# A change to a kernel

A Trainium2 kernel in raw Bass. Each change is traced through the code before it is run; then its result is given, and at the end why.

## The inputs

From the reference program:

~~~python
D_MODEL = 1024
BATCH = 1
SEQ = 512
DEPTH = 4
N_MIXERS = 4
EPS = 1e-6
D_FF = 2816
FFN_CONV = 3
D_RNN = 1280
LRU_BLOCKS = 10
LRU_BLK = D_RNN // LRU_BLOCKS
LRU_CONV = 4
LRU_C = 8.0
D_INNER = 2 * D_MODEL
SSD_HEAD_DIM = 64
SSD_HEADS = D_INNER // SSD_HEAD_DIM
SSD_GROUPS = 4
SSD_HPG = SSD_HEADS // SSD_GROUPS
SSD_STATE = 128
SSD_CONV = 4
SSD_CHUNK = 128
SSD_GN = SSD_GROUPS * SSD_STATE
SSD_CONV_DIM = D_INNER + 2 * SSD_GN
SSD_IN = D_INNER + SSD_CONV_DIM + SSD_HEADS
SWA_HEAD_DIM = 64
SWA_Q_HEADS = D_MODEL // SWA_HEAD_DIM
SWA_KV_HEADS = 4
SWA_GQA = SWA_Q_HEADS // SWA_KV_HEADS
SWA_IN = (SWA_Q_HEADS + 2 * SWA_KV_HEADS) * SWA_HEAD_DIM
WINDOW = 128
SWA_BLOCK = 128
ROPE_THETA = 500000.0
ROT_DIM = SWA_HEAD_DIM // 4
HGRN_EXPAND = 128
HGRN_HEADS = D_MODEL // HGRN_EXPAND
HGRN_DK = HGRN_EXPAND
HGRN_DV = D_MODEL // HGRN_HEADS
HGRN_FD = HGRN_HEADS * HGRN_DK
HGRN_IN = 2 * HGRN_FD + 2 * D_MODEL
HGRN_CHUNK = 64
N_LRU = (DEPTH + 3) // 4
~~~

The reference program's inputs, by name, type and shape:

~~~text
x: float32 [1, 512, 1024]
mix_norm: float32 [4, 1024]
ffn_norm: float32 [4, 1024]
ffn_w_up: float32 [4, 1024, 5632]
ffn_conv_w: float32 [4, 3, 5632]
ffn_conv_b: float32 [4, 5632]
ffn_w_down: float32 [4, 2816, 1024]
lru_w_in: float32 [1, 1024, 2560]
lru_conv_w: float32 [1, 4, 1280]
lru_conv_b: float32 [1, 1280]
lru_w_gate: float32 [1, 10, 128, 256]
lru_b_gate: float32 [1, 10, 256]
lru_lambda: float32 [1, 1280]
lru_w_out: float32 [1, 1280, 1024]
ssd_w_in: float32 [1, 1024, 5152]
ssd_conv_w: float32 [1, 4, 3072]
ssd_conv_b: float32 [1, 3072]
ssd_dt_bias: float32 [1, 32]
ssd_a_log: float32 [1, 32]
ssd_d: float32 [1, 32]
ssd_norm: float32 [1, 2048]
ssd_w_out: float32 [1, 2048, 1024]
swa_w_in: float32 [1, 1024, 1536]
swa_q_norm: float32 [1, 64]
swa_k_norm: float32 [1, 64]
swa_sinks: float32 [1, 16]
swa_w_out: float32 [1, 1024, 1024]
hgrn_w_in: float32 [1, 1024, 4096]
hgrn_norm: float32 [1, 128]
hgrn_w_out: float32 [1, 1024, 1024]
hgrn_lower_bounds: float32 [4, 1024]
~~~

## The kernel

This version passes the check below. Parts that the changes do not touch are left out, as marked.

~~~python
from contextlib import ExitStack
import numpy as np
import concourse.bass as bass
from concourse import mybir
ALU = mybir.AluOpType
ACT = mybir.ActivationFunctionType
AX = mybir.AxisListType
F32 = mybir.dt.float32
BF16 = mybir.dt.bfloat16
F32R = mybir.dt.float32r
I32 = mybir.dt.int32
P = 128
S = 512
D = 1024
DT = D // P
DEPTH = 4
EPS = 1e-6
FF_T = 2816 // P
LRU_T = 1280 // P
LRU_C = 8.0
SSD_T = 2048 // P
SSD_G = 4
SSD_TG = SSD_T // SSD_G
SSD_R = 8
NC = S // P
SWA_Q = 16
HG_H = 8
RING = 4
PANEL = DT * P
PIECE = 2 * P
FIRST = 2
SHIFT = 512.0
LOG_EXP = "natural_log_exp_and_others"
TANH_SILU = "silu_and_others"
def parts(bounds):
    return list(zip(bounds, bounds[1:]))
OUT_PARTS = {"lru_out": parts((0, 8)), "ssd_out": parts((0, 8, 16)), "swa_out": parts((0, 8)),
             "hgrn_out": parts((0, 8))}
OUT_PARTS.update({f"dn{l}": parts((0, 8, 15, 22)) for l in range(DEPTH)})
OUT_K = {job: bounds[-1][1] for job, bounds in OUT_PARTS.items()}
OUT_K["lru_out"] = LRU_T
TAIL = LRU_T - 8
OUT_EARLY = {"lru_out": 4, "ssd_out": 4, "swa_out": 3, "hgrn_out": 4, **{f"dn{l}": 2 for l in range(DEPTH)}}
def out_panel(job, o, part):
    early, n = OUT_EARLY[job], len(OUT_PARTS[job])
    return part * early + o if o < early else n * o + part
def out_words(job):
    words = {out_panel(job, o, i): (k1 - k0) * P for o in range(DT) for i, (k0, k1) in enumerate(OUT_PARTS[job])}
    return [words[i] for i in range(len(words))]
MIXER_IN = (("lru", 2 * LRU_T), ("ssd", 1 + 10 * SSD_G), ("swa", 12), ("hgrn", 4 * HG_H))
ORDER = []
for _l, (_name, _count) in enumerate(MIXER_IN):
    ORDER += [(f"{_name}_in", [PANEL] * _count), (f"{_name}_out", out_words(f"{_name}_out"))]
    ORDER += [(f"up{_l}", [PANEL] * (2 * FF_T)), (f"dn{_l}", out_words(f"dn{_l}"))]
PANELS = [(name, i, words) for name, sizes in ORDER for i, words in enumerate(sizes)]
JOBS = [(name, len(sizes), PANEL) for name, sizes in ORDER if name.endswith(("_in", "_out"))]
PARAMS = {}
def _columns():
    at = 0
    for name, n in [("eps", 1), ("eps_shifted", 1), ("eps_sum", 1), ("mix_norm", DEPTH * DT),
                    ("lru_lambda", LRU_T), ("ffn_norm", DEPTH * DT),
                    ("ffn_conv_w", DEPTH * 3 * 2 * FF_T), ("ffn_conv_b", DEPTH * 2 * FF_T),
                    ("lru_conv_w", 4 * LRU_T), ("lru_conv_b", LRU_T), ("lru_b_gate", 2 * LRU_T),
                    ("ssd_conv_w", 4 * 24), ("ssd_conv_b", 24), ("ssd_dt_bias", 1), ("ssd_a_log", 1),
                    ("ssd_d", SSD_T), ("ssd_norm", SSD_T),
                    ("swa_q_norm", 1), ("swa_k_norm", 1), ("swa_q_partner", 1),
                    ("swa_k_partner", 1), ("swa_sinks", SWA_Q),
                    ("hgrn_norm", 1), ("hgrn_lower_bounds", DEPTH * HG_H)]:
        PARAMS[name] = (at, n)
        at += n
    return at
NPARAM = _columns()
CONSTS = {}
def _constants():
    at = 0
    for name, n in [("mean", P), ("ident", P)]:
        CONSTS[name] = (at, n)
        at += n
    return at
NCONST = _constants()
# ... lines 81 to 86 stand in the diff
        self._ctx = ctx
        self._at = (nc.sbuf_base + 31) // 32 * 32
        sb = self.sb
        self.x = sb("x_resid", [P, DT, S])
        self.w = sb("w_panel", [P, RING, PANEL])
        self.w1 = sb("w_big", [P, RING, PANEL], F32R)
        self.w2 = sb("w_rest", [P, RING, PANEL], BF16)
        self.x1 = sb("x_big", [P, DT, S], F32R)
        self.x2 = sb("x_rest", [P, DT, S], BF16)
        self.rstd = sb("rstd", [P, S])
        self.factor = sb("inner_factor", [P, S])
        at = self._at
        self.sq = sb("x_sq", [P, 2, S])
        self.sqsum = sb("x_sqsum", [P, S])
        after, self._at = self._at, at
        self.sq_parts = sb("x_sq_parts", [P, 2, S], F32R)
        self.sq_high = sb("x_sq_high", [P, S], F32R)
        self._at = after
        self.par = sb("params", [P, NPARAM])
        self.shifted_gain = sb("shifted_gain", [P, 2 * DEPTH * DT])
        self.con = sb("consts", [P, NCONST])
        self.mean = sb("mean_big", [P, P], F32R)
        base = self._at
        self.y1 = sb("y_big", [P, SSD_T, S], F32R)
        self.y2 = sb("y_rest", [P, SSD_T, S], BF16)
        self.arena_at = self._at
        self.arena = sb("arena", [P, (SBUF_END - self._at) // 4])
        self._at = base
        self.y = sb("y_plain", [P, SSD_T, S])
        self._at = base
        self.g1 = sb("g_big", [P, FF_T, S], F32R)
        self.g2 = sb("g_rest", [P, FF_T, S], BF16)
        self.ffn_raw = sb("ffn_raw", [P, 2, 2, S + 2])
        self.ffn_silu = sb("ffn_silu_out", [P, 2, S])
        self.ps = ctx.enter_context(nc.psum_tensor("psum", [P, 8, S], F32))
        self._sems = {}
        self.rounded, self.pads = 0, 0
        self.panel0, self.tile0, self.bank0, self.count, p, t, bank = {}, {}, {}, {}, 0, 0, 0
        for name, sizes in ORDER:
            tiles = DT if name in OUT_PARTS else len(sizes)
            self.panel0[name], self.tile0[name], self.bank0[name] = p, t, bank
            self.count[name] = len(sizes)
            p, t, bank = p + len(sizes), t + tiles, (bank + tiles) % 4
    def sb(self, name, shape, dt=F32):
        size = int(np.prod(shape[1:])) * (2 if dt == BF16 else 4)
        at = self._at
        self._at = (at + size + 31) // 32 * 32
        return self.nc.alloc_sbuf_tensor_at(name, shape, dt, offset=at)
    def s(self, name):
        if name not in self._sems:
            self._sems[name] = self._ctx.enter_context(self.nc.semaphore(name))
        return self._sems[name]
    def p(self, name, i=0):
        a, n = PARAMS[name]
        assert i < n if isinstance(i, int) else True
        return self.par[:, bass.ds(i + a, 1)]
    def c(self, name, lo=0, hi=None):
        a, n = CONSTS[name]
        return self.con[:, a + lo:a + (n if hi is None else hi)]
    def slot(self, job, i):
        return (self.panel0[job] + i) % RING
    def bank(self, job, i):
        return (self.bank0[job] + i) % 4
    def free(self, job, i):
        g = self.tile0[job] + i
        return g + 1
    def evicted(self, job, i):
        return 4 + self.tile0[job] + i + 1
    def rounds(self, n):
        return n + 1 + FIRST
    def split(self, job, i):
        return self.panel0[job] + i + 1
    def used(self, job, i):
        return self.panel0[job] + i + 1
def weights_sync(sp, k, n):
    job, i, words = PANELS[n]
    if n >= RING:
        sp.wait_ge(k.s("panel_split"), n - RING + 1)
    if n == RING:
        sp.wait_ge(k.s("first_rest"), FIRST)
    sp.dma_start(k.w[:, n % RING, 0:words], k.dram[job][i][:, 0:words]).then_inc(k.s(f"panel_landed{n % RING}"), 16)
def round_until(act, k, last):
    while k.rounded <= min(last, len(PANELS) - 1):
        n = k.rounded
        slot, words = n % RING, PANELS[n][2]
        if n >= RING:
            act.wait_ge(k.s("panel_used"), n - RING + 1)
        act.wait_ge(k.s(f"panel_landed{slot}"), 16 * (n // RING + 1))
        act.activation(k.w1[:, slot, 0:words], k.w[:, slot, 0:words], ACT.Copy, scale=(SHIFT - 1) / SHIFT
                       ).then_inc(k.s("panel_big"), 1)
        k.rounded += 1
def round_ahead(act, k, job, i):
    round_until(act, k, k.panel0[job] + i + RING)
POOL_ROUNDS = 2 * LRU_T - 1 + RING
def weights_gpsimd(pool, k, n, between=None):
# ... lines 182 to 197 left out
    rest.then_inc(k.s("panel_split"), 1)
# ... lines 199 to 203 left out
def first_rest(eng, k, n, half):
    eng.wait_ge(k.s("panel_big"), FIRST * half + n + 1)
    size = PANEL // 2 if n > half else PIECE
    for at in range(half * PANEL // 2, (half + 1) * PANEL // 2, size):
        a = slice(at, at + size)
        rest = eng.tensor_tensor(k.w2[:, n, a], k.w[:, n, a], k.w1[:, n, a].bitcast(F32), ALU.subtract)
    rest.then_inc(k.s("panel_split" if half else "first_rest"), 1)
def in_big(pe, k, job, i, k0=0, k1=DT, m=P, fresh=None, bank=None):
    slot = k.slot(job, i)
    out = k.ps[0:m, k.bank(job, i) if bank is None else bank, :]
    for q in range(k0, k1):
        if fresh is not None:
            pe.wait_ge(k.s("x_hi"), DT * fresh + q + 1)
        pe.matmul(out, k.w1[:, slot, q * m:(q + 1) * m], k.x1[:, q, :], start=q == 0, stop=False)
def in_rest(pe, k, job, i, k0=0, k1=DT, m=P, fresh=None, bank=None):
    slot = k.slot(job, i)
    out = k.ps[0:m, k.bank(job, i) if bank is None else bank, :]
    for q in range(k0, k1):
        if fresh is not None:
            pe.wait_ge(k.s("x_split"), DT * fresh + q + 1)
        mm = pe.matmul(out, k.w2[:, slot, q * m:(q + 1) * m], k.x2[:, q, :], start=False, stop=q == DT - 1)
    if k1 == DT:
        mm.then_inc(k.s("panel_used"), 1)
def in_tile(pe, k, job, i, k0=0, k1=DT, m=P, fresh=None, bank=None):
    in_big(pe, k, job, i, k0, k1, m, fresh, bank)
    pe.wait_ge(k.s("panel_split"), k.split(job, i))
    in_rest(pe, k, job, i, k0, k1, m, fresh, bank)
def in_begin(pe, k, job, i):
    pe.wait_ge(k.s("panel_big"), k.rounds(k.panel0[job] + i))
    pe.wait_ge(k.s("banks_free"), k.free(job, i))
def out_steps(pe, k, job, o, k0, k1, y1, y2):
    out, kt = k.ps[:, k.bank(job, o), :], OUT_K[job]
    taken = [(out_panel(job, o, part), p0, p1, max(k0, p0), min(k1, p1))
             for part, (p0, p1) in enumerate(OUT_PARTS[job]) if max(k0, p0) < min(k1, p1)]
    tail = job == "lru_out" and k1 > 8
    for panel, p0, p1, lo, hi in taken:
        slot = k.slot(job, panel)
        if lo == p0:
            pe.wait_ge(k.s("panel_big"), k.rounds(k.panel0[job] + panel))
        if lo == 0:
            pe.wait_ge(k.s("banks_free"), k.free(job, o))
        for q in range(lo, hi):
            pe.matmul(out, k.w1[:, slot, (q - p0) * P:(q - p0 + 1) * P], y1[:, q, :], start=q == 0, stop=False)
    if tail:
        lru_tail_big(pe, k, o, y1)
    for panel, p0, p1, lo, hi in taken:
        slot = k.slot(job, panel)
        if lo == p0:
            pe.wait_ge(k.s("panel_split"), k.split(job, panel))
        for q in range(lo, hi):
            mm = pe.matmul(out, k.w2[:, slot, (q - p0) * P:(q - p0 + 1) * P], y2[:, q, :],
                           start=False, stop=q == kt - 1)
        if hi == p1:
            mm.then_inc(k.s("panel_used"), 1)
    if tail:
        lru_tail_rest(pe, k, o, y2)
def lru_tail_big(pe, k, o, y1):
    b, out = LruBuffers(k), k.ps[:, k.bank("lru_out", o), :]
    pe.wait_ge(k.s("lru_tail_split"), o + 1)
    for q in range(TAIL):
        pe.matmul(out, b.tail1[:, o, q * P:(q + 1) * P], y1[:, 8 + q, :], start=False, stop=False)
def lru_tail_rest(pe, k, o, y2):
    b, out = LruBuffers(k), k.ps[:, k.bank("lru_out", o), :]
    for q in range(TAIL):
        mm = pe.matmul(out, b.tail2[:, o, q * P:(q + 1) * P], y2[:, 8 + q, :], start=False, stop=q == TAIL - 1)
    mm.then_inc(k.s("lru_out_done"), 1)
def lru_tail_gpsimd(pool, k, o):
    b = LruBuffers(k)
    pool.wait_ge(k.s("lru_tail_landed"), 16)
    pool.tensor_scalar(b.tail1[:, o, :], b.tail[:, o, :], (SHIFT - 1) / SHIFT, 1.0, ALU.mult, ALU.mult
                       ).then_inc(k.s("lru_tail_big"), 1)
    pool.wait_ge(k.s("lru_tail_big"), o + 1)
    pool.tensor_tensor(b.tail2[:, o, :], b.tail[:, o, :], b.tail1[:, o, :].bitcast(F32), ALU.subtract
                       ).then_inc(k.s("lru_tail_split"), 1)
def gain(k, c, o, n=1):
    a = PARAMS["ffn_norm" if c % 2 else "mix_norm"][0] + DT * (c // 2) + o
    return k.par[:, a:a + n]
def out_tensor(pe, k, job, ready, begun):
    kt = OUT_K[job]
    pe.wait_ge(k.s(ready), kt)
# ... lines 284 to 294 stand in the diff
    if o >= 3:
        act.wait_ge(k.s("sq_summed"), (DT - 1) * c + o - 2)
    act.activation(k.sq[:, o % 2, :] if o else k.ps[:, 7, :], k.x[:, o, :], ACT.Square
                   ).then_inc(k.s("x_squared"), 1)
def residual_scalar(act, k, c, job):
    n = len(OUT_PARTS[job])
    for o in range(DT):
        last = out_panel(job, o, n - 1)
        if n > 1 or o == DT - 1:
            round_ahead(act, k, job, last - 1 if n > 1 else last - 2)
        act.wait_ge(k.s("banks_free"), k.evicted(job, o))
        if o < DT - 2:
            round_ahead(act, k, job, last)
        scaled_x(act, k, c, o)
        if o < DT - 2:
            square_x(act, k, c, o)
    square_x(act, k, c, DT - 2)
    square_x(act, k, c, DT - 1)
    round_ahead(act, k, job, last)
def first_scalar(act, k):
    b = LruBuffers(k)
    act.preload_act_table_set(LOG_EXP)
    softplus_scalar(act, k, "lru_softplus", b.t3, b.t1, 3)
    act.wait_ge(k.s("gains_landed"), 16)
    first_round(act, k, 0, 0)
# ... lines 320 to 334 stand in the diff
    for o in POOL_SQUARES:
        pool.wait_ge(k.s(f"x{o}_landed"), 16)
        if o >= 3:
            pool.wait_ge(k.s("sq_summed"), o - 2)
        for half in range(2):
            at = slice(half * PIECE, (half + 1) * PIECE)
            sq = pool.tensor_tensor(k.sq[:, o % 2, at], k.x[:, o, at], k.x[:, o, at], ALU.mult)
        sq.then_inc(k.s("x_squared_pool"), 1)
        if o in (2, 3):
            first_rest(pool, k, o - 2, 1)
def x_squared(c, o):
    return DT * c + o + 1 - len(POOL_SQUARES) if c or o > 1 else 1
def sum_squares(dve, k, c, o):
    if o == 0:
        return
    if c == 0 and o in POOL_SQUARES:
        dve.wait_ge(k.s("x_squared_pool"), o)
    else:
        dve.wait_ge(k.s("x_squared"), x_squared(c, o))
    if o > 1:
        dve.wait_ge(k.s("sq_summed"), (DT - 1) * c + o - 1)
    dve.tensor_tensor(k.ps[:, 7, :] if o < DT - 1 else k.sqsum[:, :], k.sq[:, o % 2, :], k.ps[:, 7, :], ALU.add
                      ).then_inc(k.s("sq_summed"), 1)
def part_squares(dve, k, c):
    dve.wait_ge(k.s("sq_summed"), (DT - 1) * (c + 1))
    dve.tensor_copy(k.sq_parts[:, 0, :], k.sqsum[:, :]).then_inc(k.s("sq_parted"), 1)
    dve.wait_ge(k.s("sq_parted"), c + (HG_PARTED if c == 2 * DEPTH - 1 else 0))
    dve.tensor_tensor(k.sq_parts[:, 1, :], k.sqsum[:, :], k.sq_parts[:, 0, :].bitcast(F32), ALU.subtract
# ... lines 363 to 369 stand in the diff
    gains = gain(k, c, 0, n * DT).rearrange("p (l o) -> p l o", o=DT)
    shifted = k.shifted_gain[:, :].rearrange("p (l s o) -> p l s o", s=2, o=DT)[:, c // 2:c // 2 + n, c % 2]
    dve.tensor_scalar(shifted, gains, 1 / SHIFT, None, ALU.mult).then_inc(k.s("gains_shifted"), 1)
def first_vector(dve, k):
    b = LruBuffers(k)
    dve.wait_ge(k.s("gains_landed"), 16)
    shift_gain(dve, k, 0)
    softplus = Chain(dve, k, "lru_softplus")
    softplus(dve.tensor_scalar(b.nlam, k.par[:, PARAMS["lru_lambda"][0]:PARAMS["lru_lambda"][0] + LRU_T], -1.0, None,
# ... lines 379 to 398 stand in the diff
        add_to_residual(dve, k, job, o)
        if c is None:
            continue
        if o and ahead:
            split_x(dve, k, c, o - 1)
            if o < DT - 1:
                sum_squares(dve, k, c, o - 1)
        elif not ahead and o < DT - 1:
            split_x(dve, k, c, o)
            if o < DT - 2:
                sum_squares(dve, k, c, o)
    if c is not None:
        split_x(dve, k, c, DT - 1)
        sum_squares(dve, k, c, DT - 2)
        sum_squares(dve, k, c, DT - 1)
        if c % 2:
            part_squares(dve, k, c)
def add_to_residual(dve, k, job, o):
    if job == "lru_out":
        dve.wait_ge(k.s("lru_out_done"), o + 1)
    else:
        dve.wait_ge(k.s("panel_used"), k.used(job, out_panel(job, o, len(OUT_PARTS[job]) - 1)))
    x = k.x[:, o, :]
    dve.scalar_tensor_tensor(x, k.ps[:, k.bank(job, o), :], SHIFT, x, ALU.mult, ALU.add
                             ).then_inc(k.s("banks_free"), 1)
def inverse_root(act, k, out, mean, name, n, shift=1.0):
    act.activation(out, mean, ACT.Ln, bias=k.p("eps" if shift == 1.0 else "eps_shifted"), scale=shift ** -2
                   ).then_inc(k.s(name + "_log"), 1)
    act.wait_ge(k.s(name + "_log"), n)
    act.activation(out, out, ACT.Exp, scale=-0.5).then_inc(k.s(name), 1)
def norm_scalar(act, k, c):
    if c in (1, 2, 4, 6):
        act.preload_act_table_set(LOG_EXP)
    act.wait_ge(k.s("norm_summed"), c + 1)
    inverse_root(act, k, k.rstd[:, :], k.ps[:, 4, :], "rstd", c + 1, SHIFT)
def pad(dve, k, out):
    k.pads += 1
    dve.memset(out, 0.0).then_inc(k.s("padded"), 1)
    dve.wait_ge(k.s("padded"), k.pads)
def norm_vector(dve, k, c):
    dve.wait_ge(k.s("rstd"), c + 1)
def mean_scale(features):
    return float(np.sqrt(D / features))
def norm_tensor(pe, k, c):
    if c == 0:
        pe.wait_ge(k.s("params_landed"), 32)
    pe.wait_ge(k.s("sq_summed"), (DT - 1) * (c + 1))
    pe.matmul(k.ps[:, 4, :], k.c("mean"), k.sqsum[:, :], start=True, stop=True
              ).then_inc(k.s("norm_summed"), 1)
def norm_in_parts(pe, k, l):
    parted = 2 * l + (HG_PARTED if l == DEPTH - 1 else 0)
    pe.wait_ge(k.s("sq_parted"), parted + 1)
    pe.matmul(k.ps[:, 4, :], k.mean[:, :], k.sq_parts[:, 0, :], start=True, stop=False)
    pe.wait_ge(k.s("sq_parted"), parted + 2)
    pe.matmul(k.ps[:, 4, :], k.mean[:, :], k.sq_parts[:, 1, :], start=False, stop=True
              ).then_inc(k.s("norm_summed"), 1)
class Chain:
    def __init__(self, eng, k, name, n=0):
        self.eng, self.k, self.name, self.n = eng, k, name, n
    def __call__(self, ins):
        self.n += 1
        ins.then_inc(self.k.s(self.name), 1)
        self.eng.wait_ge(self.k.s(self.name), self.n)
class Arena:
    def __init__(self, k, at=0):
        self.k, self.at = k, at
    def take(self, *shape, dt=F32):
        n = int(np.prod(shape))
        words = n if dt != BF16 else (n + 1) // 2
# ... lines 468 to 481 left out
def ffn_tensor(pe, k, l):
    job = f"up{l}"
    for i in range(2):
        in_begin(pe, k, job, i)
        in_tile(pe, k, job, i, fresh=None if i else 2 * l + 1)
    norm_in_parts(pe, k, l)
    for first in range(2, 2 * FF_T, 2):
        for i in (first, first + 1):
            in_begin(pe, k, job, i)
            in_big(pe, k, job, i)
        for i in (first, first + 1):
            pe.wait_ge(k.s("panel_split"), k.split(job, i))
            in_rest(pe, k, job, i)
    job, early = f"dn{l}", OUT_EARLY[f"dn{l}"]
# ... lines 496 to 501 left out
def ffn_scalar(act, k, l):
    n, job = FF_T * l, f"up{l}"
# ... lines 504 to 528 left out
    if l == DEPTH - 1:
        round_until(act, k, len(PANELS) - 1)
# ... lines 531 to 535 left out
        job, i = f"up{l}", up_panel(j, half)
# ... lines 537 to 549 left out
        taps(j, 0, out, "ffn_lin_biased", "ffn_lin_tapped")
        dve.wait_ge(k.s("ffn_lin_tapped"), 2 * (n + j + 1))
        dve.wait_ge(k.s("ffn_silu"), n + j + 1)
        dve.tensor_tensor(out, out, k.ffn_silu[:, j % 2, :], ALU.mult).then_inc(k.s("ffn_gated"), 1)
    def rest(j):
        dve.wait_ge(k.s("ffn_hi"), n + j + 1)
        dve.scalar_tensor_tensor(k.g2[:, j, :], k.g1[:, j, :].bitcast(F32), 1 - SHIFT, k.ps[:, lin_bank(j), :],
                                 ALU.mult, ALU.add).then_inc(k.s("g_split"), 1)
    for j in range(FF_T):
        evict(j, 1)
        if j:
            gate(j - 1)
        evict(j, 0)
        taps(j, 1, k.ps[:, 4, :], "ffn_gate_biased", "ffn_gate_tapped")
        if j:
            rest(j - 1)
    gate(FF_T - 1)
    rest(FF_T - 1)
def softplus_scalar(act, k, name, n_abs, e, ready=2):
    act.wait_ge(k.s(name), ready)
    act.activation(e, n_abs, ACT.Exp, scale=-1.0).then_inc(k.s(name + "_exp"), 1)
def softplus_begin(dve, chained, x, size, out):
    chained(dve.tensor_scalar(out, x, 0.0, None, ALU.max))
    chained(dve.scalar_tensor_tensor(size, x, -1.0, x, ALU.mult, ALU.max))
def softplus_ratio(dve, k, name, chained, size, e, z, square):
    dve.wait_ge(k.s(name + "_exp"), 1)
    chained(dve.tensor_scalar(z, e, 2.0, None, ALU.add))
    chained(dve.reciprocal(z, z))
    chained(dve.tensor_tensor(z, e, z, ALU.mult))
    chained(dve.tensor_tensor(square, z, z, ALU.mult))
    chained(dve.tensor_scalar(size, square, 1.0 / 17, None, ALU.mult))
def softplus_series(dve, chained, size, e, odds):
    for odd in odds:
        chained(dve.scalar_tensor_tensor(size, size, 1.0 / odd, e, ALU.add, ALU.mult))
def softplus_join(dve, chained, size, z, out):
    chained(dve.scalar_tensor_tensor(size, size, 1.0, z, ALU.add, ALU.mult))
    chained(dve.scalar_tensor_tensor(out, size, 2.0, out, ALU.mult, ALU.add))
def softplus_end(dve, k, name, chained, size, e, z, out):
    softplus_ratio(dve, k, name, chained, size, e, z, e)
    softplus_series(dve, chained, size, e, (15, 13, 11, 9, 7, 5, 3))
    softplus_join(dve, chained, size, z, out)
class LruBuffers:
    def __init__(self, k):
        a = Arena(k)
        self.gate = a.take(4, S)
        self.raw = a.take(2, S + 3)
        self.conv = a.take(2, S)
        self.a, self.root, self.wu = (a.take(4, S) for _ in range(3))
        self.half_rate = a.take(LRU_T)
        self.quarter_rate = a.take(LRU_T)
        self.half_bias = a.take(2 * LRU_T)
        self.nlam, self.t0, self.t1, self.t2, self.t3, self.t4, self.t5 = (a.take(LRU_T) for _ in range(7))
        self.gate_w = a.take(LRU_T * 256)
        self.tail = a.take(DT, TAIL * P)
        free = slice(LRU_T, LRU_T + DT * TAIL * P // S)
        self.tail1 = k.y1[:, free, :].rearrange("p t s -> p (t s)").rearrange("p (o c) -> p o c", o=DT)
        self.tail2 = k.y2[:, free, :].rearrange("p t s -> p (t s)").rearrange("p (o c) -> p o c", o=DT)
LRU_BEGUN = 8
ROOTED, DRIVEN, SCANNED, JOINED = range(4)
def raw_tile(j):
    return 2 * j
def gate_tile(j):
    return 2 * j + 1
def lru_y(k, j):
    return k.ps[:, 5 if j == LRU_T - 1 else 7 if j % 2 else 4, :]
def lru_step(j, step):
    if j < LRU_T - 2:
        return 4 * j + step + 1
    return 4 * (LRU_T - 2) + 2 * step + j - (LRU_T - 2) + 1
# ... lines 619 to 627 stand in the diff
    chained(dve.tensor_tensor(ratio, e, ratio, ALU.mult))
    chained(dve.tensor_tensor(e, z, ratio, ALU.mult))
    chained(dve.tensor_scalar(size, e, 1.0 / 17, None, ALU.mult))
    softplus_series(dve, chained, size, e, (15, 13, 11, 9, 7, 5, 3))
    chained(dve.scalar_tensor_tensor(size, size, 1.0, z, ALU.add, ALU.mult))
    chained(dve.scalar_tensor_tensor(rate, size, 2.0, b.t0, ALU.mult, ALU.add))
    dve.tensor_scalar(b.half_rate, rate, -LRU_C / 2, None, ALU.mult).then_inc(k.s("lru_constants"), 1)
    dve.tensor_scalar(b.quarter_rate, rate, LRU_C / 4, None, ALU.mult).then_inc(k.s("lru_constants"), 1)
def lru_tensor(pe, k):
    b = LruBuffers(k)
    job = "lru_in"
    def first_rests(q):
        for i in range(FIRST):
            if q == 0:
                pe.wait_ge(k.s("first_rest"), FIRST)
            elif q == DT // 2:
                pe.wait_ge(k.s("panel_split"), k.split(job, i))
            in_rest(pe, k, job, i, q, q + 1, fresh=0)
    def first():
        pe.wait_ge(k.s("banks_free"), k.free(job, FIRST - 1))
        for q in range(DT):
            for i in range(FIRST):
                if q % (DT // 2) == 0:
                    pe.wait_ge(k.s("panel_big"), FIRST * (q // (DT // 2)) + i + 1)
                in_big(pe, k, job, i, q, q + 1, fresh=0)
# ... lines 653 to 659 stand in the diff
    def gates(j):
        pe.wait_ge(k.s("banks_free"), k.evicted(job, raw_tile(j)))
        if j == 0:
            pe.wait_ge(k.s("mixer_landed"), 16)
        if j:
            pe.wait_ge(k.s("lru_gates_read"), 2 * j)
            pe.wait_ge(k.s("lru_gated"), j)
        at = j * 2 * P
        pe.matmul(k.ps[:, 5, :], b.gate_w[:, at:at + P], b.conv[:, j % 2, :], start=True, stop=True
                  ).then_inc(k.s("lru_r_done"), 1)
        pe.matmul(k.ps[:, 6, :], b.gate_w[:, at + P:at + 2 * P], b.conv[:, j % 2, :], start=True, stop=True
                  ).then_inc(k.s("lru_i_done"), 1)
    def out(o, k0, k1):
# ... lines 673 to 679 stand in the diff
        project(raw_tile(j))
        gates(j - 1)
        project(gate_tile(j))
    out(0, 0, LRU_BEGUN - 2)
    gates(LRU_T - 1)
    out(1, 0, LRU_BEGUN - 2)
    for o in (2, 3):
        out(o, 0, LRU_BEGUN - 1)
    for o in (0, 1):
        out(o, LRU_BEGUN - 2, LRU_BEGUN - 1)
    for o in range(OUT_EARLY["lru_out"]):
        out(o, LRU_BEGUN - 1, LRU_BEGUN)
def lru_scalar(act, k):
    b = LruBuffers(k)
    job = "lru_in"
    def gelu(j):
        act.wait_ge(k.s("banks_free"), k.evicted(job, gate_tile(j)))
        gate = b.gate[:, j % 4, :]
        act.activation(gate, gate, ACT.Gelu_apprx_tanh).then_inc(k.s("lru_gelu"), 1)
    def gates(j):
        r, i = k.ps[:, 5, :], k.ps[:, 6, :]
        if j == 0:
            act.wait_ge(k.s("lru_constants"), 3)
        act.wait_ge(k.s("lru_r_done"), j + 1)
        if j >= 4:
            act.wait_ge(k.s("lru_y"), lru_step(j - 4, SCANNED))
        act.activation(b.root[:, j % 4, :], r, ACT.Tanh, bias=b.half_bias[:, bass.ds(j, 1)], scale=0.5
                       ).then_inc(k.s("lru_gates_read"), 1)
        act.wait_ge(k.s("lru_i_done"), j + 1)
        act.activation(i, i, ACT.Tanh, bias=b.half_bias[:, bass.ds(j + LRU_T, 1)], scale=0.5
                       ).then_inc(k.s("lru_gates_read"), 1)
    def decay(j):
        r, a = b.root[:, j % 4, :], b.a[:, j % 4, :]
        rate, quarter = b.half_rate[:, bass.ds(j, 1)], b.quarter_rate[:, bass.ds(j, 1)]
        act.wait_ge(k.s("lru_gates_read"), 2 * j + 1)
        act.activation(a, r, ACT.Exp, bias=rate, scale=rate).then_inc(k.s("lru_decay"), 1)
        act.wait_ge(k.s("lru_decay"), 2 * j + 1)
        act.activation(r, r, ACT.Tanh, bias=quarter, scale=quarter).then_inc(k.s("lru_decay"), 1)
    def root(j):
        pair = b.root[:, j % 4:j % 4 + 2, :]
        act.wait_ge(k.s("lru_decay"), 2 * j + 4)
        act.activation(pair, pair, ACT.Sqrt, scale=0.25).then_inc(k.s("lru_root"), 1)
    def high(j):
        act.wait_ge(k.s("lru_y"), lru_step(j, JOINED))
        act.activation(k.y1[:, j, :], lru_y(k, j), ACT.Copy, scale=1 / SHIFT).then_inc(k.s("lru_y_hi"), 1)
    for j in range(LRU_T):
        round_ahead(act, k, job, raw_tile(j))
        if j:
            gates(j - 1)
            decay(j - 1)
        if j < LRU_T - 1:
            round_ahead(act, k, job, gate_tile(j))
        if j >= 3:
            high(j - 3)
        if j >= 2 and j % 2 == 0:
            root(j - 2)
            gelu(j - 2)
            gelu(j - 1)
    gates(LRU_T - 1)
    decay(LRU_T - 1)
    root(LRU_T - 2)
    high(LRU_T - 3)
    gelu(LRU_T - 2)
    gelu(LRU_T - 1)
    for j in range(LRU_T - 2, LRU_T):
        high(j)
    k.rounded += 1
    act.wait_ge(k.s("panel_split"), k.split(job, gate_tile(LRU_T - 1) + RING))
    round_ahead(act, k, "lru_out", 1)
def lru_vector(dve, k):
    b = LruBuffers(k)
    job = "lru_in"
    def raw(j):
        dve.wait_ge(k.s("panel_used"), k.used(job, raw_tile(j)))
        if j >= 2:
            dve.wait_ge(k.s("banks_free"), k.evicted(job, raw_tile(j - 2)))
        dve.tensor_tensor(b.raw[:, j % 2, 3:], k.ps[:, k.bank(job, raw_tile(j)), :], k.rstd[:, :], ALU.mult
                          ).then_inc(k.s("lru_raw"), 1)
    def bias(j):
        dve.wait_ge(k.s("lru_raw"), j + 1)
        dve.tensor_scalar(k.ps[:, k.bank(job, raw_tile(j)), :], b.raw[:, j % 2, 3:], k.p("lru_conv_w", j + 3 * LRU_T),
                          k.p("lru_conv_b", j), ALU.mult, ALU.add).then_inc(k.s("lru_tapped"), 1)
    def tap(j, n):
        conv, at = k.ps[:, k.bank(job, raw_tile(j)), :], 2 - n
# ... lines 764 to 766 left out
        dve.scalar_tensor_tensor(b.conv[:, j % 2, :] if n == 2 else conv, b.raw[:, j % 2, at:at + S],
                                 k.p("lru_conv_w", j + at * LRU_T), conv, ALU.mult, ALU.add
# ... lines 769 to 786 left out
    def scaled(j):
        dve.wait_ge(k.s("lru_y"), lru_step(j, ROOTED))
        dve.wait_ge(k.s("lru_root"), j // 2 + 1)
        if j < LRU_T - 1:
# ... lines 791 to 817 left out
    for j in range(LRU_T):
# ... lines 819 to 837 left out
    six, seven, eight, nine = range(LRU_T - 4, LRU_T)
# ... lines 839 to 864 left out
class SsdBuffers:
    def __init__(self, k):
# ... lines 867 to 887 left out
        self.size, self.e = (k.ps[:, 6, n * P:(n + 1) * P] for n in range(2))
        split = own[:, 6:8, :].rearrange("p n l -> p (n l)").bitcast(BF16)
        self.parts = [split[:, n * P:(n + 1) * P] for n in range(3)]
# ... lines 891 to 985 left out
def ssd_tensor(pe, k):
    b = SsdBuffers(k)
    job = "ssd_in"
    chunk = [slice(c * P, (c + 1) * P) for c in range(NC)]
    def dt(g, i):
        if i:
            return
        in_begin(pe, k, job, 0)
        in_tile(pe, k, job, 0, fresh=2)
    def tile_(n, part):
        if part < 2:
            if part == 0:
                in_begin(pe, k, job, ssd_tile(n))
            in_big(pe, k, job, ssd_tile(n), 4 * part, 4 * part + 4)
        else:
            pe.wait_ge(k.s("panel_split"), k.split(job, ssd_tile(n)))
            in_rest(pe, k, job, ssd_tile(n))
        if n == 0 and part == 0:
            norm_tensor(pe, k, 2)
# ... lines 1005 to 1103 left out
    def norm(g, _):
        pe.wait_ge(k.s("ssd_sqsum"), SSD_TG * (g + 1))
        pe.wait_ge(k.s("ssd_off"), SSD_TG * (g + 1))
        pe.matmul(k.ps[:, 7, :], k.c("mean"), k.sqsum[:, :], start=True, stop=True
# ... lines 1108 to 1136 left out
def ssd_scalar(act, k):
# ... lines 1138 to 1142 left out
    for rows, lo, to in ((slice(SSD_ROWS, P), 0, b.right), (slice(0, SSD_ROWS), S // 2, b.pairs)):
# ... lines 1144 to 1146 left out
    def dt(g, i):
# ... lines 1148 to 1152 left out
        softplus_scalar(act, k, "ssd_softplus", b.size, b.e)
# ... lines 1154 to 1238 left out
def ssd_vector(dve, k):
    b = SsdBuffers(k)
    job = "ssd_in"
# ... lines 1242 to 1244 left out
    softplus, chain = Chain(dve, k, "ssd_softplus"), Chain(dve, k, "ssd_chain")
    def dt(g, i):
        if i == 0:
# ... lines 1248 to 1256 left out
            softplus_begin(dve, softplus, b.cs, b.size, b.dt)
        elif i == 1:
            softplus_ratio(dve, k, "ssd_softplus", softplus, b.size, b.e, b.q, b.e2)
            softplus_series(dve, softplus, b.size, b.e2, (15, 13, 11, 9, 7, 5, 3))
        elif i == 2:
            softplus_join(dve, softplus, b.size, b.q, b.dt)
            dve.wait_ge(k.s("ssd_decays"), 1)
            dve.wait_ge(k.s("ssd_table_landed"), 32)
            chain(dve.tensor_scalar(b.size, b.dt, b.ea, -1.0, ALU.mult, ALU.mult))
            chain(dve.tensor_tensor_scan(b.cs, b.ones, b.size, 0.0, ALU.mult, ALU.add))
# ... lines 1267 to 1402 left out
class HgrnBuffers:
    def __init__(self, k):
# ... lines 1405 to 1416 left out
        self.e = a.take(DEPTH, HG_H)
# ... lines 1418 to 1442 left out
def hgrn_tensor(pe, k):
    b = HgrnBuffers(k)
    job = "hgrn_in"
    chunk = [slice(c * P, (c + 1) * P) for c in range(NC)]
    def half(h, i):
        n, part = 4 * h + i // 2, i % 2
        fresh = 6 if n == 0 else None
        if part == 0:
            in_begin(pe, k, job, n)
            in_big(pe, k, job, n, fresh=fresh)
            if n == 1:
                norm_tensor(pe, k, 6)
        else:
            pe.wait_ge(k.s("panel_split"), k.split(job, n))
            in_rest(pe, k, job, n, fresh=fresh)
# ... lines 1458 to 1461 left out
    def level(h, n):
# ... lines 1463 to 1468 left out
        elif n > 1:
# ... lines 1470 to 1502 left out
    def tail(h, t):
# ... lines 1504 to 1512 left out
        elif t == 1:
# ... lines 1514 to 1518 left out
        elif t == 2:
# ... lines 1520 to 1523 left out
        elif t == 3:
# ... lines 1525 to 1535 left out
        elif t == 4 and h >= HG_PARTED:
            pe.wait_ge(k.s("hgrn_sq"), HG_PARTED + h + 1)
            pe.matmul(k.ps[:, 4, :], k.c("mean"), k.sq[:, h % 2, :], start=True, stop=True
                      ).then_inc(k.s("hgrn_sum"), 1)
        elif t == 4:
            pe.wait_ge(k.s("hgrn_sq"), 2 * h + 2)
            pe.matmul(k.ps[:, 4, :], k.mean[:, :], k.sq_high[:, :], start=True, stop=False)
            pe.wait_ge(k.s("sq_parted"), 2 * DEPTH - 2 + h + 1)
            pe.matmul(k.ps[:, 4, :], k.mean[:, :], k.sq_parts[:, h % 2, :], start=False, stop=True
# ... lines 1545 to 1553 left out
def hgrn_scalar(act, k):
    b = HgrnBuffers(k)
    job = "hgrn_in"
    def half(h, i):
# ... lines 1558 to 1570 left out
        elif i == 4:
            round_ahead(act, k, job, 4 * h + 1)
        elif i == 7:
# ... lines 1574 to 1589 left out
    def tail(h, t):
# ... lines 1591 to 1594 left out
        elif t == 1:
# ... lines 1596 to 1600 left out
        elif t == 3:
# ... lines 1602 to 1606 left out
        elif t == 4:
# ... lines 1608 to 1613 left out
        elif t == 7:
# ... lines 1615 to 1620 left out
def hgrn_vector_early(dve, k):
    b = HgrnBuffers(k)
    chain = Chain(dve, k, "hgrn_lb")
    low0, n = PARAMS["hgrn_lower_bounds"]
    low = k.par[:, low0:low0 + n].rearrange("p (l h) -> p l h", l=DEPTH)
# ... lines 1626 to 1628 left out
    chain(dve.tensor_tensor(b.e, low, b.top.unsqueeze(1).to_broadcast([P, DEPTH, HG_H]), ALU.subtract))
def hgrn_vector(dve, k):
    b = HgrnBuffers(k)
    job = "hgrn_in"
# ... lines 1633 to 1643 left out
    def half(h, i):
# ... lines 1645 to 1653 left out
        elif i == 3:
# ... lines 1655 to 1663 left out
        elif i == 5:
            dve.tensor_tensor(b.i[:, h % 2, :], raw, k.rstd[:, :], ALU.mult).then_inc(k.s("banks_free"), 1)
        elif i == 7:
# ... lines 1667 to 1669 left out
    def level(h, n):
# ... lines 1671 to 1696 left out
        ps = level_bank(k, h, n)
# ... lines 1698 to 1702 left out
        span_, to = (P, attn) if n > HG_NEAR else (HG_BLOCK, b.near[:, h % 2])
        to = to.rearrange("p c (n two b) -> p c n two b", two=2, b=B)[:, :, :, 1, :]
        if n == 1:
            ps = both[:, :, 1, :].rearrange("p c (n two b) -> p c n two b", two=2, b=1)[:, :, :, 1, :]
        elif n > HG_NEAR:
# ... lines 1708 to 1712 left out
    def tail(h, t):
# ... lines 1714 to 1724 left out
        elif t == 3 and h < HG_PARTED:
# ... lines 1726 to 1728 left out
        elif t == 6:
# ... lines 1730 to 1732 left out
        elif t == 7:
# ... lines 1734 to 1736 left out
        elif t == 8:
# ... lines 1738 to 1783 left out
def swa_events():
    ev, fill = [], 0
    for slot in range(SWA_FIRST + 19):
# ... lines 1787 to 1789 left out
        if i == 1:
            ev += [("mean", 0, 0), ("mean", 1, 0)]
        elif 2 <= i < SWA_V:
# ... lines 1793 to 1797 left out
        elif i in (SWA_V, SWA_V + 1):
# ... lines 1799 to 1826 left out
def swa_tensor(pe, k):
    b = SwaBuffers(k)
    job = "swa_in"
    def tile_(i, _):
        in_begin(pe, k, job, i)
        if i == 1:
            in_big(pe, k, job, i)
            norm_tensor(pe, k, 4)
            pe.wait_ge(k.s("panel_split"), k.split(job, i))
            in_rest(pe, k, job, i)
        else:
            in_tile(pe, k, job, i, fresh=None if i else 4)
    def mean(i, _):
# ... lines 1840 to 1913 left out
    do = {"tile": tile_, "mean": mean, "turn_v": turn_v, "stat": stat, "score": score, "turn": turn, "pv": pv,
# ... lines 1915 to 1919 left out
def swa_scalar(act, k):
    b = SwaBuffers(k)
    job = "swa_in"
# ... lines 1923 to 1929 left out
    def mean(i, _):
# ... lines 1931 to 1974 left out
    do = {"tile": tile_, "mean": mean, "turn_v": turn_v, "factor": factor, "score": score, "copied": copied,
# ... lines 1976 to 1979 left out
def swa_vector(dve, k):
    b = SwaBuffers(k)
    job = "swa_in"
# ... lines 1983 to 1986 left out
    dve.tensor_scalar(b.sinks, k.par[:, bass.ds(PARAMS["swa_sinks"][0], SWA_Q)], -1.0, None, ALU.mult).then_inc(k.s("swa_setup"), 1)
# ... lines 1988 to 2017 left out
    def score(un, _):
# ... lines 2019 to 2021 left out
        elif un == 2:
# ... lines 2023 to 2068 left out
def swa_gpsimd(pool, k, panel):
    if panel == 13:
        swa_weighted(pool, k, 0)
    elif panel == 14:
        for un in (1, 2):
            swa_weighted(pool, k, un)
    elif panel == 15:
# ... lines 2076 to 2082 left out
def program(nc, dram, layers):
    with ExitStack() as ctx:
# ... lines 2085 to 2087 left out
        def _(sp):
            n, half = PARAMS["ffn_norm"][0], PANEL // 2
            sp.dma_start(k.par[:, 0:n], dram["params"][:, 0:n]).then_inc(k.s("gains_landed"), 16)
            for o in range(DT):
                if o < FIRST:
                    sp.dma_start(k.w[:, o, 0:half], dram["lru_in"][o][:, 0:half]).then_inc(k.s(f"first_landed{o}"), 16)
                sp.dma_start(k.x[:, o, :], dram["x"][:, o, :]).then_inc(k.s(f"x{o}_landed"), 16)
# ... lines 2095 to 2097 left out
            sp.dma_start(k.con[:, :], dram["consts"]).then_inc(k.s("params_landed"), 16)
            sp.dma_start(k.par[:, n:], dram["params"][:, n:]).then_inc(k.s("params_landed"), 16)
# ... lines 2100 to 2102 left out
            for n in range(RING, len(PANELS)):
                weights_sync(sp, k, n)
                if n == raw_tile(4):
# ... lines 2106 to 2113 left out
        def _(pool):
            first_squares(pool, k)
            for n in range(FIRST, len(PANELS)):
                ssd_gpsimd(pool, k, n - k.panel0["ssd_in"])
                weights_gpsimd(pool, k, n, swa_between(pool, k, n - k.panel0["swa_in"]))
                if raw_tile(5) <= n < raw_tile(5) + DT:
                    lru_tail_gpsimd(pool, k, n - raw_tile(5))
# ... lines 2121 to 2128 left out
        def _(act):
            first_scalar(act, k)
            norm_scalar(act, k, 0)
            act.wait_ge(k.s("params_landed"), 32)
# ... lines 2133 to 2146 left out
        def _(dve):
            dve.memset(k.rstd[:, :], 0.0).then_inc(k.s("banks_free"), 4)
            first_vector(dve, k)
            dve.wait_ge(k.s("params_landed"), 32)
# ... lines 2151 to 2221 left out
def layout(inputs):
    a = {n: np.asarray(v) for n, v in inputs.items()}
    out = {"x": a["x"][0].T.reshape(DT, P, S).transpose(1, 0, 2)}
    for l in range(DEPTH):
        out[f"up{l}"] = panels(a["ffn_w_up"][l], DT, [span(t * P) for j in range(FF_T) for t in (FF_T + j, j)])
        out[f"dn{l}"] = out_panels(f"dn{l}", a["ffn_w_down"][l])
    out["lru_in"] = panels(a["lru_w_in"][0], DT, [span(t * P) for j in range(LRU_T) for t in (LRU_T + j, j)])
# ... lines 2229 to 2232 left out
    par = {
# ... lines 2234 to 2239 left out
        "lru_b_gate": columns(a["lru_b_gate"][0].reshape(LRU_T, 2, P).transpose(1, 0, 2)),
# ... lines 2241 to 2251 left out
    out["params"] = np.concatenate([par[n] for n in PARAMS], axis=1)
    i = np.arange(P)
    const = {"mean": np.full((P, P), 1 / D), "ident": np.eye(P)}
# ... lines 2255 to 2290 left out
~~~

## The check

Each version is built for the chip and then run in the instruction-level simulator with its race detector on. The run must end, and the outputs must be finite and agree with the reference within bounds. A version can fail by a data race, a semaphore race, a deadlock, NaN or inf, wrong values, a read of memory that it has not written, or a refusal by the build. The simulator fills memory that was never written with NaN and refuses most reads of bytes that still belong to an earlier tile.

## Change 1, to the kernel above

~~~diff
--- before.py
+++ after.py
@@ -81,6 +81,7 @@
 LEVELS = [1, 2, 4, 8, 16, 32, 64]
 SBUF_END = 229344
 POOL_SQUARES = range(1, 6)
+VECTOR_SCALES = 5
 class Core:
     def __init__(self, nc, ctx, dram):
         self.nc, self.dram = nc, dram
@@ -284,11 +285,15 @@
     for o in range(DT):
         out_steps(pe, k, job, o, begun if o < OUT_EARLY[job] else 0, kt, k.y1, k.y2)
 def scaled_x(act, k, c, o):
+    high_x(act, k, c, o)
+    if o >= 2:
+        act.wait_ge(k.s("x_split"), DT * c + o - 1)
+    scale_x(act, k, c, o)
+def high_x(act, k, c, o):
     at = DT * c + o
     act.activation(k.x1[:, o, :], k.x[:, o, :], ACT.Identity, scale=k.shifted_gain[:, at:at + 1]
                    ).then_inc(k.s("x_hi"), 1)
-    if o >= 2:
-        act.wait_ge(k.s("x_split"), DT * c + o - 1)
+def scale_x(act, k, c, o):
     act.activation(k.ps[:, 5 + o % 2, :], k.x[:, o, :], ACT.Identity, scale=gain(k, c, o)
                    ).then_inc(k.s("x_scaled"), 1)
 def square_x(act, k, c, o):
@@ -320,15 +325,21 @@
     act.wait_ge(k.s("gains_shifted"), 1)
     for o in range(DT):
         act.wait_ge(k.s(f"x{o}_landed"), 16)
-        scaled_x(act, k, 0, o)
+        high_x(act, k, 0, o)
+        if o != VECTOR_SCALES:
+            if o >= 2:
+                act.wait_ge(k.s("x_split"), o - 1)
+            scale_x(act, k, 0, o)
         if o == 0:
             square_x(act, k, 0, o)
             first_round(act, k, 1, 0)
-        elif o not in POOL_SQUARES:
-            square_x(act, k, 0, o)
         if o in (2, 3):
             first_round(act, k, o - 2, 1)
     k.rounded = FIRST
+    round_until(act, k, 2)
+    for o in range(1, DT):
+        if o not in POOL_SQUARES:
+            square_x(act, k, 0, o)
     round_until(act, k, 3)
 def first_squares(pool, k):
     first_rest(pool, k, 0, 0)
@@ -363,7 +374,10 @@
                       ).then_inc(k.s("sq_parted"), 1)
 def split_x(dve, k, c, o):
     dve.wait_ge(k.s("x_hi"), DT * c + o + 1)
-    dve.wait_ge(k.s("x_scaled"), DT * c + o + 1)
+    if c == 0 and o == VECTOR_SCALES:
+        dve.wait_ge(k.s("x_scaled_vector"), 1)
+    else:
+        dve.wait_ge(k.s("x_scaled"), DT * c + o + 1 - (DT * c + o > VECTOR_SCALES))
     dve.scalar_tensor_tensor(k.x2[:, o, :], k.x1[:, o, :].bitcast(F32), 1 - SHIFT, k.ps[:, 5 + o % 2, :],
                              ALU.mult, ALU.add).then_inc(k.s("x_split"), 1)
 def shift_gain(dve, k, c, n=1):
@@ -379,20 +393,31 @@
                                ALU.mult))
     softplus_begin(dve, softplus, b.nlam, b.t3, b.t0)
     pad(dve, k, b.raw[:, :, 0:3])
-    for o in range(DT):
+    lru_softplus_end(dve, k, softplus)
+    split_x(dve, k, 0, 0)
+    first_rest(dve, k, 1, 0)
+    for o in (1, 2):
         split_x(dve, k, 0, o)
-        if o == 0:
-            first_rest(dve, k, 1, 0)
-        if o == DT - 2:
-            dve.wait_ge(k.s("params_landed"), 32)
-            dve.tensor_copy(k.mean[:, :], k.c("mean"))
-            shift_gain(dve, k, 2, DEPTH - 1)
-            shift_gain(dve, k, 1, DEPTH)
-            bias0 = PARAMS["lru_b_gate"][0]
-            dve.tensor_scalar(b.half_bias, k.par[:, bias0:bias0 + 2 * LRU_T], 0.5, None, ALU.mult
-                              ).then_inc(k.s("lru_constants"), 1)
         sum_squares(dve, k, 0, o)
-    lru_softplus_end(dve, k, softplus)
+    split_x(dve, k, 0, 3)
+    dve.wait_ge(k.s(f"x{VECTOR_SCALES}_landed"), 16)
+    dve.wait_ge(k.s("x_split"), VECTOR_SCALES - 1)
+    dve.tensor_scalar(k.ps[:, 5 + VECTOR_SCALES % 2, :], k.x[:, VECTOR_SCALES, :], gain(k, 0, VECTOR_SCALES), None,
+                      ALU.mult).then_inc(k.s("x_scaled_vector"), 1)
+    sum_squares(dve, k, 0, 3)
+    for o in (4, 5, 6):
+        split_x(dve, k, 0, o)
+    sum_squares(dve, k, 0, 4)
+    split_x(dve, k, 0, 7)
+    for o in (5, 6, 7):
+        sum_squares(dve, k, 0, o)
+    dve.wait_ge(k.s("params_landed"), 32)
+    dve.tensor_copy(k.mean[:, :], k.c("mean"))
+    shift_gain(dve, k, 2, DEPTH - 1)
+    shift_gain(dve, k, 1, DEPTH)
+    bias0 = PARAMS["lru_b_gate"][0]
+    dve.tensor_scalar(b.half_bias, k.par[:, bias0:bias0 + 2 * LRU_T], 0.5, None, ALU.mult
+                      ).then_inc(k.s("lru_constants"), 1)
 def residual_vector(dve, k, c, job):
     ahead = job in ("lru_out", "swa_out", "hgrn_out")
     for o in range(DT):
@@ -619,9 +644,8 @@
 def lru_softplus_end(dve, k, chained):
     b = LruBuffers(k)
     e, z = b.t1, b.t2
-    size, ratio, rate = (k.ps[:, 7, 16 * n:16 * n + LRU_T] for n in range(3))
+    size, ratio, rate = (k.ps[:, 4, 16 * n:16 * n + LRU_T] for n in range(3))
     dve.wait_ge(k.s("lru_softplus_exp"), 1)
-    dve.wait_ge(k.s("sq_summed"), DT - 1)
     chained(dve.tensor_scalar(ratio, e, 2.0, None, ALU.add))
     chained(dve.reciprocal(ratio, ratio))
     chained(dve.tensor_tensor(z, e, ratio, ALU.mult))
@@ -653,7 +677,6 @@
             if q:
                 first_rests(q - 1)
         first_rests(DT - 1)
-        norm_tensor(pe, k, 0)
     def project(i):
         in_begin(pe, k, job, i)
         in_tile(pe, k, job, i)
@@ -673,7 +696,11 @@
         pe.wait_ge(k.s("lru_y_split"), k1)
         out_steps(pe, k, "lru_out", o, k0, k1, k.y1, k.y2)
     first()
-    project(raw_tile(1))
+    in_begin(pe, k, job, raw_tile(1))
+    in_big(pe, k, job, raw_tile(1))
+    norm_tensor(pe, k, 0)
+    pe.wait_ge(k.s("panel_split"), k.split(job, raw_tile(1)))
+    in_rest(pe, k, job, raw_tile(1))
     project(gate_tile(1))
     gates(0)
     for j in range(2, LRU_T):
~~~

### Trace

1. The hunks in order.
- `VECTOR_SCALES = 5` is a new constant.
- `scaled_x` is divided into `high_x` (writes `x1`, raises `x_hi`) and `scale_x` (writes PSUM bank `5 + o % 2`, raises `x_scaled`).
- `first_scalar` skips `scale_x` at o=5, rounds panel 2 before squaring tiles 6 and 7, then rounds panel 3.
- `split_x` waits on `x_scaled_vector` for tile 5 and lowers the later `x_scaled` thresholds by one.
- `first_vector` is reordered: the softplus end comes first, there is a new `tensor_scalar` into bank 6, and the params work comes last.
- `lru_softplus_end` moves its scratch from bank 7 to bank 4 and drops its `sq_summed` wait.
- `lru_tensor` moves `norm_tensor(0)` between the big and rest halves of `raw_tile(1)`.

2. `scaled_x` for c≥1 keeps its order: high, wait `x_split >= DT*c+o-1`, scale. The `x_split` total per c stays 8, so at c=1, o=2 the wait is 9, which is tile 0 of that round. Nothing shifts here.

3. `x_scaled` thresholds. In c=0 ScalarE raises it for o=0..4 (1..5), o=6 (6) and o=7 (7). `split_x` asks `o+1` up to 4, then 7-1=6 and 8-1=7. At c=1, o=0 it asks 9-1=8, and the eighth increment is exactly that tile. At c=7, o=7 it asks 63, and the total is 64-1=63. Exact. Whether an unprinted line also waits on `x_scaled` cannot be seen.

4. Banks 5 and 6 during the first pass. Tile 3 goes to bank 6 by ScalarE and is read by `split_x(3)`. Could the new VectorE write to bank 6 overtake that read? `dve.wait_ge(k.s("x_split"), VECTOR_SCALES - 1)` is 4, so splits 0..3 have completed. Is ScalarE still in bank 6? Split 3 itself waited `x_scaled >= 4`, and ScalarE's next bank 6 write is tile 7, behind `x_split >= 6`, which includes split 5. Tile 4 in bank 5 waits for 3, and tile 6 in bank 5 waits for 5, hence split 4. While VectorE writes bank 6, ScalarE can only be in bank 5. No collision is possible.

5. The new operation's operands: `k.x[:, 5, :]` in SBUF after `x5_landed >= 16`; scalar `gain(k, 0, 5)`, mix_norm column 5, covered by the `gains_landed` wait at the top of `first_vector`; fp32 output to PSUM. All are legal on VectorE, and 4-byte writes meet the Trainium skill's PSUM page rule. The same-engine read in `split_x(5)` waits `x_scaled_vector >= 1`, and a semaphore is one of the cures that the VectorE page names for a stale read-after-write. The value is x·gain as before.

6. Does sum 1 still see ScalarE's square of tile 0 in bank 7? `sum_squares(1)` waits only `x_squared_pool >= 1`, but `split_x(1)` stands before it and waits `x_scaled >= 2`. ScalarE issues square 0 before scale 1 and its queue is strict FIFO. That order survives the edit, since sum 1 still follows split 1.

7. Square buffers. GpSimd writes tiles 1..5. Tile 4 waits `sq_summed >= 2` and tile 5 waits 3. ScalarE writes tile 6 to slot 0 after `sq_summed >= 4`, so sum 4 has read the slot; tile 7 goes to slot 1 after 5. `x_squared` becomes 1, 2, 3 for tiles 0, 6, 7, and the formula gives 7-5=2 and 8-5=3. Every sum also waits for its predecessor, so the late group 5, 6, 7 reads bank 7 after it is written. Sum 7 puts its result in `sqsum`.

8. Deadlock in the first pass. VectorE: the softplus end needs `lru_softplus_exp`, which ScalarE raises after `lru_softplus >= 3`, reached before the pad. Split 0 needs scale 0, which needs `gains_shifted >= 1`, raised at the start. `first_rest(dve, 1, 0)` needs `panel_big >= 2`, which ScalarE reaches after square 0 with no wait on a split. ScalarE at o=2 then needs `x_split >= 1`, already given; at o=3 it needs 2.
- Sum 1 stands before split 2 and needs GpSimd's square 1, behind only `first_rest(0,0)` and `x1_landed`.
- Sum 2 stands before split 3 and needs square 2, which has no sum wait.
- Sum 3 needs GpSimd square 3, after its `first_rest(0,1)` on `panel_big >= 3`. ScalarE gives that after o=2, which needs only split 0.
- Split 6 needs scale 6, which needs split 4. Sum 4 needs square 4, behind `first_rest(1,1)` on `panel_big >= 4`, given after o=3 with split 1.
- Split 7 needs scale 7, which needs split 5.

9. Later part: sum 6 needs ScalarE square 6, now behind `round_until(2)`. With n=2 that waits only for `panel_landed2 >= 16`. The load of panel 2 is in unprinted sync lines; its previous user needed it before the first norm's evictions too. Square 6 needs sum 4, which is issued on VectorE before sum 6. Progress continues, and `round_until(3)` has no consumer wait since 3 < RING.

10. TensorE. `in_begin` for tile 2 needs `panel_big >= 5` (four first rounds, then panel 2) and `banks_free >= 3`, met by the initial memset's 4. The big half writes bank 2. `norm_tensor` needs `sq_summed >= 7` and `params_landed >= 32`, and writes bank 4. If panel 2's rounding had remained behind the norm there would be a cycle, but it precedes the squares. Then `panel_split >= 3` comes from GpSimd's panel 2 pass after its three first rests. The open group in bank 2 is untouched by the norm's start flag in bank 4, because a zero region is one bank.

11. Bank 4 as softplus scratch without the removed wait. The wait protected bank 7 from the running sum; the new bank holds no sum. Its next writer is the norm matmul behind `sq_summed >= 7`. The last readers of `rate` are the `half_rate` and `quarter_rate` instructions, earlier in VectorE's strict FIFO than sum 7. Columns 0..9, 16..25 and 32..41 do not overlap. Each link is chained, and the two rate readers follow a chained write. Inputs pair PSUM with SBUF: `tensor_tensor(ratio, e, ratio)` and `tensor_tensor(e, z, ratio)` have one PSUM tensor each.

12. `lru_constants` now rises in another order (rates, then half_bias), but ScalarE waits for all 3, and one engine raises them. `half_bias` and the later `shift_gain` calls follow `params_landed >= 32`. `k.mean` is first used behind `sq_parted`, later on VectorE. `first_rest` still reaches 2 before the sync engine reloads slot 0, and slot 1 follows it on the same queue.

13. Reuse of banks by the gates: matmuls into 5 and 6 wait `banks_free >= 5`, from a VectorE eviction after all splits; bank 4 is rewritten by VectorE only behind work that needs `rstd`, hence after ScalarE's read. One semaphore is added; the total used cannot be formed from the printed lines, but growth is one.

14. Weighing: no fault was found. The riskiest new access is VectorE's write of bank 6 for tile 5, closed before it by `x_split >= 4` and after it by ScalarE's `x_split >= 6` for tile 7. The second is the bank 4 scratch, closed by `sq_summed >= 7`. The remaining risk lies in unprinted sync and weight lines. The forecast is a pass.

Verdict before the run: it passes the check (chance of passing: 91 in 100).

### Result

The version passed the check. It also gave the right result on a Trainium2 chip.

## Why change 1 passed

A near version failed with a semaphore race:

~~~text
SemaphoreRace: DVE (I-17228) waits for semaphore $206 x_scaled >= 5, which can be met by Activation (I-13570) (incremented it to 5) and also by DVE (I-17222) (incremented it to 6): on hardware the wait may pass after either.
~~~

From that version to this one:

~~~diff
--- before.py
+++ after.py
@@ -329,5 +329,5 @@
         if o != VECTOR_SCALES:
             if o >= 2:
-                act.wait_ge(k.s("x_split"), o if o - 1 == VECTOR_SCALES else o - 1)
+                act.wait_ge(k.s("x_split"), o - 1)
             scale_x(act, k, 0, o)
         if o == 0:
@@ -375,5 +375,8 @@
 def split_x(dve, k, c, o):
     dve.wait_ge(k.s("x_hi"), DT * c + o + 1)
-    dve.wait_ge(k.s("x_scaled"), DT * c + o + 1)
+    if c == 0 and o == VECTOR_SCALES:
+        dve.wait_ge(k.s("x_scaled_vector"), 1)
+    else:
+        dve.wait_ge(k.s("x_scaled"), DT * c + o + 1 - (DT * c + o > VECTOR_SCALES))
     dve.scalar_tensor_tensor(k.x2[:, o, :], k.x1[:, o, :].bitcast(F32), 1 - SHIFT, k.ps[:, 5 + o % 2, :],
                              ALU.mult, ALU.add).then_inc(k.s("x_split"), 1)
@@ -401,5 +404,5 @@
     dve.wait_ge(k.s("x_split"), VECTOR_SCALES - 1)
     dve.tensor_scalar(k.ps[:, 5 + VECTOR_SCALES % 2, :], k.x[:, VECTOR_SCALES, :], gain(k, 0, VECTOR_SCALES), None,
-                      ALU.mult).then_inc(k.s("x_scaled"), 1)
+                      ALU.mult).then_inc(k.s("x_scaled_vector"), 1)
     sum_squares(dve, k, 0, 3)
     for o in (4, 5, 6):
~~~

The place most easily broken is the hand-over of x tile 5's scaled copy, now written to bank 6 by VectorE while ScalarE scales the other tiles. VectorE issues that write before `split_x` of tile 4. In the near version both engines raised `x_scaled`. Tile 4's split waited for `x_scaled >= 5`, a count that ScalarE's scale of tile 4 was meant to supply. VectorE's own increment could supply it first, and the split would then read bank 5 before ScalarE had written it. The message says this: met by Activation (5) and by DVE (6). The near version's longer `x_split` wait at tile 6 ordered only later increments.

Here VectorE raises `x_scaled_vector`, and only tile 5's split waits on it. `x_scaled` has ScalarE alone: 1 to 5 for tiles 0 to 4, then 6 and 7. The term `- (DT * c + o > VECTOR_SCALES)` matches: 6 for tile 6, 7 for tile 7, 8 for the next round's tile 0. Bank 6 is guarded by `x_split >= 4` before the write and `x_split >= 6` before ScalarE's tile 7. The rule, that a threshold must not be reachable through another engine's unordered increment in place of the one meant to supply it, comes from the message.

The trace in hindsight. Steps 3, 4 and 5 decided it: the recount of `x_scaled`, the guards on bank 6 and the separate `x_scaled_vector`. They hold, though the trace never said why a shared semaphore would race.

Step 10 is false in one clause: "If panel 2's rounding had remained behind the norm". It was never there: before the change `round_until(act, k, 3)` already ended `first_scalar`, ahead of `norm_scalar`.

Steps 9 and 13 lean partly on left-out lines (the load of panel 2, later bank 4 writes). The result settles that the run ends, the doubt on unprinted `x_scaled` waits and that the added semaphore fits.

To carry over. When part of a producer's work moves to a second engine, check whether both now raise one semaphore; if their increments are unordered, recount every threshold as though the other engine's came first.
